# A change to a kernel

A Trainium2 kernel in raw Bass. Each change is traced through the code before it is run; then its result is given, and at the end why.

## The inputs

From the reference program:

~~~python
D_MODEL = 1024
BATCH = 1
SEQ = 512
DEPTH = 4
DEC_BATCH = 8
DEC_SEQ = 1
PAST_LEN = 4096
PAGE_SIZE = 128
N_MIXERS = 3
N_SCONV_LAYERS = (DEPTH + 2) // 3
N_RWKV_LAYERS = (DEPTH + 1) // 3
N_GLA_LAYERS = DEPTH // 3
CONV_W = 3
RMS_EPS = 1e-6
N_MOD = 6
RWKV_HEAD = 64
RWKV_HEADS = D_MODEL // RWKV_HEAD
RWKV_DECAY_LORA = 64
RWKV_A_LORA = 64
RWKV_GATE_LORA = 128
RWKV_GN_EPS = 64e-5
GLA_HEADS = 4
GLA_DK_TOTAL = D_MODEL // 2
GLA_DV_TOTAL = D_MODEL
GLA_DK = GLA_DK_TOTAL // GLA_HEADS
GLA_DV = GLA_DV_TOTAL // GLA_HEADS
GLA_GATE_RANK = 16
GLA_GATE_NORMALIZER = 16.0
GLA_CHUNK = 64
D_FF = ((8 * D_MODEL // 3 + 127) // 128) * 128
kernel_name = 'hybrid_sconv_rwkv7_gla_convffn_adaln_step'
~~~

The reference program's inputs, by name, type and shape:

~~~text
x_prompt: float32 [1, 512, 1024]
x_sample: float32 [8, 1, 1024]
state_conv_a: float32 [2, 8, 2, 1024]
state_shift_b: float32 [1, 8, 1024]
state_wkv_b: float32 [1, 8, 16, 64, 64]
state_gla_c: float32 [1, 8, 4, 128, 256]
state_conv_ffn: float32 [4, 8, 2, 2816]
c_prompt: float32 [1, 1024]
c_sample: float32 [8, 1024]
ada_w: float32 [4, 1024, 6144]
ada_b: float32 [4, 6144]
norm_g: float32 [4, 4, 1024]
sconv_w_in: float32 [2, 1024, 3072]
sconv_conv_w: float32 [2, 3, 1024]
sconv_w_out: float32 [2, 1024, 1024]
rwkv_mu: float32 [1, 6, 1024]
rwkv_w_rkv: float32 [1, 3, 1024, 1024]
rwkv_w0: float32 [1, 1024]
rwkv_w1: float32 [1, 1024, 64]
rwkv_w2: float32 [1, 64, 1024]
rwkv_a0: float32 [1, 1024]
rwkv_a1: float32 [1, 1024, 64]
rwkv_a2: float32 [1, 64, 1024]
rwkv_g1: float32 [1, 1024, 128]
rwkv_g2: float32 [1, 128, 1024]
rwkv_k_k: float32 [1, 1024]
rwkv_k_a: float32 [1, 1024]
rwkv_r_k: float32 [1, 16, 64]
rwkv_lnx_w: float32 [1, 1024]
rwkv_lnx_b: float32 [1, 1024]
rwkv_w_o: float32 [1, 1024, 1024]
gla_w_in: float32 [1, 1024, 3072]
gla_wa1: float32 [1, 1024, 16]
gla_wa2: float32 [1, 16, 512]
gla_ba: float32 [1, 512]
gla_onorm_g: float32 [1, 256]
gla_w_o: float32 [1, 1024, 1024]
ffn_w_up: float32 [4, 1024, 5632]
ffn_conv_w: float32 [4, 3, 2816]
ffn_conv_b: float32 [4, 2816]
ffn_w_down: float32 [4, 2816, 1024]
~~~

## The kernel

This version passes the check below. Parts that the changes do not touch are left out, as marked.

~~~python
import math
from contextlib import ExitStack
import concourse.bass as bass
from concourse import mybir
F32 = mybir.dt.float32
F32R = mybir.dt.float32r
ALU = mybir.AluOpType
ACT = mybir.ActivationFunctionType
AX = mybir.AxisListType
P = 128
D = 1024
TP = 512
NS = 8
T = TP + NS
HALF = T // 2
KT = D // P
# ... lines 17 to 49 left out
def trunk_kernel(nc, A, O, depth):
    ctx = ExitStack()
    with ctx:
# ... lines 53 to 217 left out
        bank = [ctx.enter_context(nc.psum_tensor(f"bank{i}", [P, 512], F32)) for i in range(8)]
# ... lines 219 to 235 left out
        tile_free = [sem(f"tile_free{i}") for i in range(2)]
# ... lines 237 to 288 left out
        gsq_done, gss_mm, gon_std, gon_done = sem("gsq_done"), sem("gss_mm"), sem("gon_std"), sem("gon_done")
# ... lines 290 to 314 left out
        rk_ready, bonus_mm, g_mm, gated, yhi_done, xy_ready = (sem("rk_ready"), sem("bonus_mm"), sem("g_mm"),
                                                               sem("gated"), sem("yhi_done"), sem("xy_ready"))
# ... lines 317 to 349 left out
        count = dict(blk=0, tile=0, unit=0, ada=GT, norm=0, split=0)
# ... lines 351 to 360 left out
        pre = 0
        for l in range(depth):
            mixer = l % 3
            norm("pre", l, mod=mod_m, group=2 * l, pre=pre, post=post, full=mixer == 1, half=2 * l + 1)
            count["split"] += 1
            pre += 1
            if mixer == 0:
                phase("sconv", l, KT // 2, 6, 6, 2, 6, pre=pre)
            elif mixer == 1:
                phase("rproj", l, 1, 28, 28, 0, GT, pre=pre)
                phase("rwkv", l, 0, 0, 0, 0, 0)
            else:
                phase("gproj", l, 1, 26, 26, 0, GT, pre=pre)
                phase("gla", l, 0, 0, 0, 0, 0)
            hid_x = mixer == 0
            phase("out", l, KT // 2, 2, 2, 0, 0, pre=pre,
                  x=((hid_hi, hid_lo, hid_ready, count["unit"] - KT), (u_hi, u_lo, xy_ready, 0),
                     (go_hi, go_lo, xy_ready, KT))[mixer],
                  proj=proj if hid_x else proj_b)
            norm("post", l, mod=mod_m, sub=1, post=post, proj=proj if hid_x else proj_b, half=2 * l + 2)
            post += 1
            norm("pre", l, mod=mod_f, group=2 * l + 1, pre=pre, post=post, full=False, half=2 * l + 2)
            count["split"] += 1
            pre += 1
            phase("up", l, FT // 2, 4, 4, 2, 0, pre=pre, up_unit=l * FT)
            phase("down", l, KT // 2, 6, 2, 0, 6 if l + 1 < depth else 0, proj=proj)
            norm("post", l, mod=mod_f, sub=3, post=post, proj=proj, half=2 * l + 3)
            post += 1
        NBLK, NUNIT = count["blk"], count["unit"]
        for p in plan:
            p["last"] = p["kind"] == "down" and p["l"] == depth - 1
        def tile_in(p, j):
            return p["tile"] // 2 + 3 + j // 2
        def halves(x, z):
            v = x.rearrange("p h (b t) -> p h b t", t=2 * z)
            return v[:, :, :, 0:z], v[:, :, :, z:2 * z]
        def head_banks(hd):
            i = 2 + 2 * (hd % 3)
            return bank[i], bank[i + 1]
        HALVES = 2 * depth
        def in_norms(h):
            return 2 <= h < HALVES
        def pair_of(p, slot):
            pair = slot + (KT // 2 if in_norms(p["ada"] // GT) else 0)
            return pair if pair < GT // 2 else None
        def raw_turn(h, pair):
            return pair if h == 1 else GT // 2 + (h - 2) * 9 + (pair - 3 if pair else 0)
        def ahead_of(h):
            return ahead["down" if h % 2 else 2 if h == 6 else 0]
        def prep_banks(k):
            i = 4 + 2 * (k % 2)
            return bank[i], bank[i + 1]
        def ada_group(p):
            return p["ada"] // GT
        block = ctx.enter_context(nc.Block())
        @block.sync
        def _(sp):
            for t in range(4):
                sp.dma_start(x_rows[:, t, :], A["x_prompt"][0, t * P:(t + 1) * P, :]).then_inc(rows_loaded, 16)
            def load_block(n, s, src, c0=0):
                sp.wait_ge(lo_done, n + 1)
                nk = src.shape[1]
                m = src.shape[2]
                sp.dma_start(w_raw[:, s, 0:nk, c0:c0 + m], src).then_inc(w_loaded[s], 16)
            def ada_columns(h, i):
                src = A["ada_w"][h // 2].rearrange("(k p) c -> p k c", p=P)
                c0 = (h % 2) * GT * P + i // KT * ADA_W
                return src[:, i % KT, c0:c0 + ADA_W]
            def load_ada_pair(h, pair):
# ... lines 430 to 449 left out
            for p in plan:
# ... lines 451 to 537 left out
                elif p["kind"] == "up":
                    w = A["ffn_w_up"][l].rearrange("(k p) c -> p k c", p=P)
                    st = A["state_conv_ffn"][l].rearrange("b r c -> (b r) c")
                    with sp.Fori(0, p["iters"]) as it:
# ... lines 542 to 585 left out
        def _(pool):
# ... lines 587 to 635 left out
            def low(n, s):
                pool.wait_ge(hi_done, n + 1)
                pool.tensor_tensor(w_lo[:, s, :, :], w_raw[:, s, :, :], w_hi[:, s, :, :].bitcast(F32),
                                   ALU.subtract).then_inc(lo_done, 1)
            def tails(q, e, ready):
                pool.wait_ge(ready, q + 1)
# ... lines 642 to 644 left out
            low(0, 0)
            for p in plan:
                n0, q0 = p["blk"], p["unit"]
                last = p["last"]
                if p["kind"] == "post" and n0 < NBLK or p["kind"] == "pre" and p["pre"] == 0:
                    low(n0 + 1, 1)
                elif p["kind"] == "sconv":
                    def conv_tile(it, e, ahead):
                        n, k = n0 + 6 * it + 3 * e, 3 * e
                        low(n + 2, k % 2)
                        low(n + 3, (k + 1) % 2)
                        tails(q0 + 2 * it + e, e, gate_ready)
                        if ahead:
                            low(n + 4, k % 2)
                    with pool.Fori(0, p["iters"] - 1) as it:
                        conv_tile(it, 0, True)
                        conv_tile(it, 1, True)
                    conv_tile(p["iters"] - 1, 0, True)
                    conv_tile(p["iters"] - 1, 1, False)
                elif p["kind"] == "rproj":
# ... lines 665 to 678 left out
                    low(n0 + 4, 0)
                    for i in range(2):
                        nb = n0 + 4 + KT * i
                        with pool.Fori(0, KT // 2) as it:
                            for e in range(2):
                                low(nb + 2 * it + e + 1, (e + 1) % 2)
                    def key_product(k):
                        pool.wait_ge(knorm_done, k + 2)
                        pool.wait_ge(kk_ready, k + 2)
                        pool.tensor_tensor(rw_k[:, k, :], rw_k[:, k, :], p_f[k % 2][:, :], ALU.mult).then_inc(keys_ready, 1)
                    for b in range(1, KT):
                        low(n0 + 20 + b, b % 2)
                        if b == KT - 2:
                            key_product(0)
                            key_product(1)
                    for k in range(2, KT):
                        key_product(k)
                elif p["kind"] == "gproj":
                    def level_args(lvl):
                        if lvl == 0:
                            pool.wait_ge(gargs_ready, G_SUM)
                        elif 2 <= lvl < NL - 1:
                            pool.wait_ge(glevel_mm, 2 * lvl)
                        elif lvl == NL - 1:
                            pool.wait_ge(g_turned, NGC)
                        z = G_LEVELS[lvl]
                        e0, e1 = halves(g_ex[2 if lvl == NL - 1 else lvl % 2][:, :, :], z)
                        G0, G1 = halves(g_G[:, :, :], z)
                        ref = G0[:, :, :, z - 1:z].to_broadcast([P, GH, TP // (2 * z), z])
                        pool.tensor_tensor(e1, G1, ref, ALU.subtract)
                        pool.tensor_tensor(e0, ref, G0, ALU.subtract).then_inc(g_pool_done, 1)
                    for b in range(2, 2 + GT):
                        low(n0 + b, b % 2)
                        lvl = {11: 0, 12: 1, 14: 2, 15: 3, 16: 4, 17: 5, 18: 6}.get(b)
                        if lvl is not None:
# ... lines 714 to 719 stand in the diff
                            pool.wait_ge(go_copied, 2 * c + g + 1)
                            ks, ts = slice(4 * g, 4 * g + 4), slice(c * GC, (c + 1) * GC)
                            pool.tensor_tensor(g_og[:, ks, ts], g_og[:, ks, ts], g_o[:, ks, ts], ALU.mult)\
                                .then_inc(g_pool_done, 1)
                    pool.wait_ge(go_copied, 2 * NGC + 1)
                    pool.tensor_tensor(g_og[:, :, TP:T], g_og[:, :, TP:T], g_o[:, :, TP:T], ALU.mult)\
                        .then_inc(g_pool_done, 1)
                    for k in range(KT):
                        pool.wait_ge(yhi_done, KT + k + 1)
                        pool.tensor_tensor(go_lo[:, k, :], prod[:, k % 2, :], go_hi[:, k, :].bitcast(F32),
                                           ALU.subtract).then_inc(xy_ready, 1)
                elif p["kind"] == "rwkv":
                    def masked(w, q, g, lvl):
                        if lvl:
                            pool.wait_ge(t1_mm, 10 * w + 2 * lvl + g - 1)
                        else:
                            pool.wait_ge(mmt_ready, 12 * w + g + 1)
                        m = head_up[:, lvl + 1, :].unsqueeze(1).to_broadcast([P, 2, HD])
                        pool.tensor_tensor(ct[:, 2 * g:2 * g + 2, :], sc[q][:, 2 * g:2 * g + 2, HD:2 * HD], m,
                                           ALU.mult).then_inc(ct_ready, 1)
                    with pool.Fori(0, NCH) as c:
                        for q in range(2):
                            for lvl in range(len(LEVELS)):
                                for g in range(2):
                                    masked(2 * c + q, q, g, lvl)
                    pool.wait_ge(bd_ready, 2 * NCH)
                    for k in range(KT):
                        pool.tensor_tensor(rw_r[:, k, :], rw_r[:, k, :], rw_k[:, k, :], ALU.mult).then_inc(rk_ready, 1)
                    for k in range(KT):
                        if k == 7:
                            low(n0, n0 % 2)
                        pool.wait_ge(yhi_done, k + 1)
# ... lines 752 to 758 stand in the diff
                    def hidden_tile(it, e, ahead):
                        tails(q0 + 2 * it + e, e, gate_ready)
                        low(n0 + 4 * it + 2 * e + 2, 0)
                        if ahead:
                            low(n0 + 4 * it + 2 * e + 3, 1)
                    with pool.Fori(0, p["iters"] - 1) as it:
                        hidden_tile(it, 0, True)
                        hidden_tile(it, 1, True)
                    hidden_tile(p["iters"] - 1, 0, True)
                    hidden_tile(p["iters"] - 1, 1, False)
                elif p["kind"] == "down":
                    iters = p["iters"] - last
                    if iters:
                        with pool.Fori(0, iters) as it:
                            for k in range(6):
                                low(n0 + 6 * it + k + 1, (k + 1) % 2)
                    if last:
                        for k in range(5):
                            low(n0 + 6 * iters + k + 1, (k + 1) % 2)
        @block.scalar
        def _(act):
            act.dma_start(c_rows[0:1, :], A["c_prompt"]).then_inc(rows_loaded, 16)
            act.dma_start(c_rows[1:NSEQ, :], A["c_sample"]).then_inc(rows_loaded, 16)
            act.dma_start(xs_rows[:, :], A["x_sample"].rearrange("b o d -> (b o) d")).then_inc(rows_loaded, 16)
            for g, r, k, ap in pieces:
                act.dma_start(vec_rows[r:r + k, g, :], ap).then_inc(vecs_loaded, 16)
            act.wait_ge(rows_loaded, 16 * NLOADS)
# ... lines 786 to 792 left out
            def high(n, s):
                act.wait_ge(w_loaded[s], 16 * half_of(n) + 16)
                act.wait_ge(block_done, n + 1)
                act.activation(w_hi[:, s, :, :], w_raw[:, s, :, :], ACT.Copy).then_inc(hi_done, 1)
# ... lines 797 to 825 left out
            high(0, 0)
# ... lines 827 to 843 left out
            for p in plan:
                l, n0, q0, t0 = p["l"], p["blk"], p["unit"], p["tile"]
                last = p["last"]
                if p["kind"] == "pre":
                    i = p["pre"]
# ... lines 849 to 857 left out
                    else:
                        half_of = lambda _n: n0 // 2
                        high(n0 + 1, 1)
                    for k in range(KT):
# ... lines 862 to 871 left out
                        if KT * p["split"] + k >= 2:
                            act.wait_ge(u_ready, KT * p["split"] + k - 1)
# ... lines 874 to 877 left out
                elif p["kind"] == "post":
                    act.wait_ge(ss_done, p["post"] + 1)
                    root()
                    if n0 < NBLK:
                        half_of = lambda _n: n0 // 2
                        high(n0 + 1, 1)
                elif p["kind"] == "sconv":
                    j = l // 3
                    def conv_tile(it, e, ahead):
# ... lines 887 to 892 left out
                        evacuate(None, k % 2, n, csb[:, e, :]).then_inc(tile_free[k % 2], 1)
                        for i in range(2, 4 + ahead):
                            half_of = lambda _n, i=i: n0 // 2 + 3 * it + (k + i) // 2
                            high(n + i, (k + i) % 2)
# ... lines 897 to 905 left out
                        conv_tile(it, 1, it < p["iters"] - 1)
                elif p["kind"] == "rproj":
# ... lines 908 to 925 left out
                    def rank_tile(s, dst):
                        act.wait_ge(block_done, n0 + 2 + s + 3)
                        act.activation(dst[:, 0:HALF], tile_ps[s][0][:, 0:HALF], ACT.Copy)
                        act.activation(dst[:, HALF:T], tile_ps[s][1][:, 0:HALF], ACT.Copy).then_inc(tile_free[s], 2)
# ... lines 930 to 968 left out
                    def prepare(b):
                        if b == 0:
                            act.wait_ge(block_done, n0 + 20 + 2)
                            for e in range(2):
                                act.wait_ge(tile_free[e], t0 // 2 + 10 + 1)
# ... lines 974 to 992 left out
                    for i, dst_slab in enumerate((rw_r, rw_k, rw_v)):
# ... lines 994 to 998 left out
                        for b in range(KT):
                            n, e = nb + b, b % 2
                            if not (i == 2 and b == KT - 1 or i == 0 and b == 0):
                                half_of = lambda _n: (n + 1) // 2
                                high(n + 1, (e + 1) % 2)
                            if i == 2:
                                prepare(b)
                            evacuate(None, e, n, dst_slab[:, b, :]).then_inc(tile_free[e], 1)
# ... lines 1007 to 1012 left out
                elif p["kind"] == "gproj":
                    def gate_rank(n, s):
                        act.wait_ge(block_done, n + 3)
                        act.activation(t_ga[:, s, 0:HALF], tile_ps[s][0][0:8, 0:HALF], ACT.Copy)
                        act.activation(t_ga[:, s, HALF:T], tile_ps[s][1][0:8, 0:HALF], ACT.Copy)\
                           .then_inc(tile_free[s], 1)
# ... lines 1019 to 1021 left out
                    high(n0 + 2, 0)
# ... lines 1023 to 1060 left out
                    for b in range(2, 2 + GT):
                        n, j = n0 + b, b - 2
                        if b < GT + 1:
                            half_of = lambda _n: (n + 1) // 2
                            high(n + 1, (b + 1) % 2)
                        if 3 <= b < 7:
                            gate_head(b - 3)
                        elif b == 7:
                            softplus()
                        elif b == 8:
                            decays()
                        elif b == 9:
                            tail_decays()
                        if 12 <= b < 16:
                            keys_out(b - 12)
                        elif 16 <= b < 24:
                            values_out(b - 16)
                        elif b == 24:
                            rows_out_of()
                        if 11 <= b < 18:
                            level_exp(b - 11)
                        if j == 2 * KT:
                            act.wait_ge(glevel_mm, 2 * (NL - 3) + 4)
                        elif j == 2 * KT + 4:
                            act.wait_ge(glevel_mm, 2 * (NL - 2) + 4)
                        evacuate(None, b % 2, n, g_in[:, j, :]).then_inc(tile_free[b % 2], 1)
                        if j % 2:
                            sums_behind(p, j // 2)
                elif p["kind"] == "gla":
                    for e in range(2):
                        act.wait_ge(tile_free[e], t0 // 2 + 1)
                    for half in range(2):
                        act.activation(g_og[:, 4 * half:4 * half + 4, :], g_og[:, 4 * half:4 * half + 4, :], ACT.Silu)\
# ... lines 1094 to 1099 stand in the diff
                            o = bank[g + 2 * (c % 2)][:, :]
                            act.activation(g_o[:, 4 * g:4 * g + 4, c * GC:(c + 1) * GC],
                                           o.rearrange("p (k t) -> p k t", k=4), ACT.Copy).then_inc(go_copied, 1)
                            if c:
                                act.wait_ge(gss_mm, 2 * (c - 1) + g + 1)
                            act.activation(sq[:, g, 0:512], o, ACT.Square).then_inc(gsq_done, 1)
                    act.wait_ge(gS_ready, NGC)
                    act.dma_start(O["gla_c_prompt"][0, 0].rearrange("h k v -> k h v"), g_S[NGC % 2][:, :, :])\
                       .then_inc(gS_out, 16)
                    act.wait_ge(gs_o_mm, 1)
                    act.activation(g_so, bank[7][:, 0:GDV], ACT.Copy).then_inc(gs_o_copied, 1)
                    act.wait_ge(gs_o_mm, 2)
                    turned = bank[7][:, GDV:2 * GDV].rearrange("p (two h c) -> p h two c", two=2, h=GH)[:, :, :, 0:NS]
                    act.activation(g_o[:, :, TP:T].rearrange("p (h two) s -> p h two s", two=2), turned, ACT.Copy)\
                       .then_inc(go_copied, 1)
                    act.activation(g_sqs.rearrange("p (h two s) -> p h two s", h=GH, two=2), turned, ACT.Square)\
                       .then_inc(gsq_done, 1)
                    act.wait_ge(gss_mm, GSS_ALL)
                    act.activation(std[:, 0:GC + NS], bank[6][:, 0:GC + NS], ACT.Sqrt,
                                   bias=eps_col[:, 0:1], scale=1.0 / GDV).then_inc(gon_std, 1)
                    for k in range(KT):
                        act.wait_ge(gon_done, k + 2)
                        act.activation(go_hi[:, k, :], prod[:, k % 2, :], ACT.Copy).then_inc(yhi_done, 1)
                elif p["kind"] == "rwkv":
                    def exponents(c, q):
                        src, b = rw_G[:, 4 * q:4 * q + 4, ds(HD * c, HD)], bd[q]
                        act.activation(b["Ep"][:, :, 1:HD + 1], src, ACT.Exp)
                        act.activation(b["Em"][:, :, :], src, ACT.Exp, scale=-1.0).then_inc(exp_done, 1)
                    for e in range(2):
                        act.wait_ge(tile_free[e], t0 // 2 + 1)
# ... lines 1130 to 1180 left out
                    act.activation(s_vec[:, 0:6, :], bank[6][:, 0:6 * HD].rearrange("p (j n) -> p j n", j=6), ACT.Copy)\
                       .then_inc(srow_copied, 1)
                    with act.Fori(0, NCH - 1) as c:
                        for q in range(2):
                            scan_step(c, q, True, True)
                    for q in range(2):
                        scan_step(NCH - 1, q, q == 0, False)
                    act.dma_start(g2[:, :], A["rwkv_g2"][0]).then_inc(g2_loaded, 16)
                    act.activation(warm[:, :], eps_col[:, :], ACT.Sqrt)
                    act.wait_ge(srow_turned, 2)
                    act.activation(rw_y[:, :, TP:T], bank[6][:, 0:KT * NS].rearrange("p (b k) -> p k b", k=KT),
                                   ACT.Copy).then_inc(srow_copied, 1)
                    act.wait_ge(srow_turned, 3)
                    act.activation(wkv_out[:, :, :], bank[7][:, :].rearrange("p (i t) -> p i t", i=KT), ACT.Copy)\
                       .then_inc(wkv_copied, 1)
                    for k in range(KT):
                        act.wait_ge(centred, max(k + 2, 3))
                        if k >= 2:
                            act.wait_ge(var_mm, k - 1)
                        act.activation(gn_tmp[:, k % 2, :], rw_y[:, k, :], ACT.Square).then_inc(csq_done, 1)
                    act.wait_ge(var_mm, KT)
                    act.activation(std[:, 0:TG], bank[4][:, 0:TG], ACT.Sqrt, bias=eps_gn[:, 0:1], scale=1.0 / HD)\
                       .then_inc(gstd_done, 1)
                    for k in range(KT):
                        act.wait_ge(gated, k + 1)
                        act.activation(u_hi[:, k, 0:TP], gated_sb[:, k % 2, 0:TP], ACT.Copy).then_inc(yhi_done, 1)
                    act.wait_ge(wkv_out_done, 32)
                    half_of = lambda _n: n0 // 2
# ... lines 1209 to 1225 stand in the diff
                    act.activation(warm[:, :], eps_col[:, :], ACT.Silu)
                    def hidden_tile(it, e, ahead):
                        nonlocal half_of
                        n, q, m = n0 + 4 * it + 2 * e, q0 + 2 * it + e, 2 * it + e
                        act.wait_ge(conv_done, q + 1)
                        act.wait_ge(tail_copied, q + 1)
                        place_state(q, e)
                        act.wait_ge(block_done, n + 3)
                        act.activation(gate[:, e, 2:2 + HALF], tile_ps[0][0][:, 0:HALF], ACT.Copy)
                        act.activation(gate[:, e, 2 + HALF:2 + TP], tile_ps[0][1][:, 0:TP - HALF], ACT.Copy)
                        act.activation(gate[:, e, TP + 4:GW:3], tile_ps[0][1][:, TP - HALF:HALF], ACT.Copy)\
                           .then_inc(gate_ready, 1)
                        act.wait_ge(gate_ready, q + 1)
                        act.sem_inc(tile_free[0], 1)
                        half_of = lambda _n: n0 // 2 + 2 * it + e + 1
                        high(n + 2, 0)
                        act.wait_ge(conv_done, q + 3)
                        act.activation(conv[:, e, 0:CWD], conv[:, e, 0:CWD], ACT.Silu,
                                       bias=vec("ffn_conv_b", l * FT + m)).then_inc(silu_done, 1)
                        if ahead:
                            high(n + 3, 1)
                        rows_to_dram(q, q0 // 2 + it, e,
                                     O["conv_ffn_prompt"][l, 0, :, ds(m * P, P)],
                                     O["conv_ffn_sample"][l, :, 1, ds(m * P, P)])
                    with act.Fori(0, p["iters"] - 1) as it:
                        hidden_tile(it, 0, True)
                        hidden_tile(it, 1, True)
                    hidden_tile(p["iters"] - 1, 0, True)
                    hidden_tile(p["iters"] - 1, 1, False)
                elif p["kind"] == "down":
                    act.activation(warm[:, :], eps_col[:, :], ACT.Sqrt)
                    def down(it, final):
                        for e in range(2):
                            for i in range(3):
# ... lines 1260 to 1262 left out
                                if not (final and last and k == 5):
                                    high(n0 + 6 * it + k + 1, (k + 1) % 2)
# ... lines 1265 to 1267 left out
                            if final and e:
                                square_last(e, n0 + 6 * it + 3 * e + 2, 2 * l + 1)
                            evacuate(None, e, n0 + 6 * it + 3 * e + 2, dst).then_inc(tile_free[e], 1)
# ... lines 1271 to 1281 left out
        def _(pe):
# ... lines 1283 to 1335 left out
            def gemm(n, s, slot, xh, xl, k0, nk, start, stop, ready=None, width=P, between=None):
                pe.wait_ge(hi_done, n + 1)
                for k in range(nk):
                    if ready is not None:
                        pe.wait_ge(ready[0], ready[1] + k + 1)
                    for i, x in enumerate((xh, xl)):
# ... lines 1342 to 1348 left out
                for k in range(nk):
                    for half in range(2):
                        mm = pe.matmul(tile_ps[slot][half][0:width, 0:HALF], w_lo[:, s, k, 0:width],
                                       xh[:, k0 + k, half * HALF:(half + 1) * HALF], start=False, stop=stop and k == nk - 1)
                return mm.then_inc(block_done, 1)
            def gemm_pair(n, pre, xh, xl, ready, hi=(uhi_done, None), weights=(w_hi, w_lo), start=True, stop=True):
                pe.wait_ge(hi_done, n + 2)
                pe.wait_ge(lo_done, n + 4)
                pe.wait_ge(us_ready, pre)
                for k in range(KT):
                    pe.wait_ge(hi[0], (ready[1] if hi[1] is None else hi[1]) + k + 1)
                    for s in range(2):
                        for i, w in enumerate(weights):
                            for half in range(2):
                                pe.matmul(tile_ps[s][half][:, 0:HALF], w[:, s, k, :],
                                          xh[:, k, half * HALF:(half + 1) * HALF],
                                          start=(start and k == 0 and i == 0), stop=False)
                    pe.wait_ge(ready[0], ready[1] + k + 1)
                    for s in range(2):
                        for half in range(2):
                            mm = pe.matmul(tile_ps[s][half][:, 0:HALF], weights[0][:, s, k, :],
                                           xl[:, k, half * HALF:(half + 1) * HALF], start=False,
                                           stop=(stop and k == KT - 1))
                        if k == KT - 1:
                            mm.then_inc(block_done, 1)
# ... lines 1374 to 1382 left out
            def token_sums(squares, first, final):
                for g in range(NG):
                    mm = pe.matmul(sums_ps[g * QUAD:(g + 1) * QUAD, 0:TG], ones[:, :], squares[:, g * TG:(g + 1) * TG],
                                   start=first, stop=final)
                return mm
            def group_sums(out, cols, squares, first, final):
                for g in range(NG):
                    mm = pe.matmul(out[g * QUAD:(g + 1) * QUAD, 0:TG], cols, squares[:, g * TG:(g + 1) * TG],
                                   start=first, stop=final)
# ... lines 1392 to 1443 left out
            for p in plan:
                l, n0, q0, a0, t0 = p["l"], p["blk"], p["unit"], p["ada"], p["tile"]
                if p["kind"] == "pre":
                    if p["pre"]:
                        statistics(p["pre"], p["half"])
# ... lines 1449 to 1459 left out
                elif p["kind"] == "sconv":
                    pe.wait_ge(mod_ready, ada_group(p))
                    pe.wait_ge(std_done, p["norm"])
                    def conv_tile(it, e, first=False):
                        q = q0 + 2 * it + e
                        turn_state(q, q0 // 2 + it, e)
                        for i in range(3):
                            k = 3 * e + i
                            if first and i == 0:
                                pe.wait_ge(tile_free[0], t0 // 2 + 1)
                                pe.wait_ge(tile_free[1], t0 // 2 + 1)
                                gemm_pair(n0, p["pre"], u_hi, u_lo, (u_ready, KT * (p["split"] - 1)))
                            elif not (first and i == 1):
                                pe.wait_ge(tile_free[k % 2], t0 // 2 + 3 * it + k // 2 + 1)
# ... lines 1474 to 1481 left out
                elif p["kind"] == "rproj":
# ... lines 1483 to 1488 left out
                    for e in range(2):
                        pe.wait_ge(tile_free[e], t0 // 2 + 1)
                    gemm_pair(n0, p["pre"], xb_hi, xb_lo, (u_ready, KT * (p["split"] - 1)), stop=False)
                    pe.wait_ge(usb_done, KT * p["pre"])
# ... lines 1493 to 1497 left out
                    gemm_pair(n0 + 2, p["pre"], u_hi, u_lo, (x_ready, 0), (xhi_done, 0), (dw_hi, dw_lo), start=False)
# ... lines 1499 to 1540 left out
                    for i in range(3):
                        x = (xb_hi, xb_lo) if i % 2 == 0 else (u_hi, u_lo)
                        nb, tb = n0 + 4 + KT * i, t0 + 4 + KT * i
                        for it in range(KT // 2):
                            for e in range(2):
                                pe.wait_ge(tile_free[e], tb // 2 + it + 1)
                                if i == it == 0:
                                    if e:
                                        gemm_pair(nb, p["pre"], xb_hi, xb_lo, (x_ready, KT), (xhi_done, KT))
# ... lines 1550 to 1556 left out
                elif p["kind"] == "gproj":
                    pe.wait_ge(mod_ready, ada_group(p))
                    for k in range(2):
                        pe.wait_ge(tile_free[k], t0 // 2 + 1)
                        gemm(n0 + k, k, k, u_hi, u_lo, 0, KT, True, True,
                             (u_ready, KT * (p["split"] - 1)) if k == 0 else None, width=8)
                    def tile_here(j):
                        pe.wait_ge(tile_free[j % 2], tile_in(p, j))
                    def gate_mm(k):
                        if k:
                            pe.wait_ge(ggate_done, k)
                        else:
                            pe.wait_ge(wa2_loaded, 16)
                            pe.wait_ge(tile_free[1], t0 // 2 + 2)
# ... lines 1571 to 1627 left out
                    for b in range(2, 2 + GT):
                        j = b - 2
                        pe.wait_ge(tile_free[b % 2], t0 // 2 + 2 + j // 2)
# ... lines 1631 to 1646 left out
                elif p["kind"] == "gla":
# ... lines 1648 to 1678 left out
                    for e in range(2):
                        pe.wait_ge(tile_free[e], t0 // 2 + 1)
# ... lines 1681 to 1686 left out
                    outputs(1)
                    pe.wait_ge(mod_ready, 2 * l + 2)
                    chunk_sums(0)
                    state_mm(2)
                    outputs(2)
                    chunk_sums(1)
                    state_mm(3)
                    outputs(3)
                    chunk_sums(2)
                    pe.wait_ge(gsample_ready, G_QD)
                    pe.wait_ge(gS_loaded, 32)
                    pe.matmul(bank[7][:, 0:GDV], g_diag[:, :], g_rows[:, P:3 * P], start=True, stop=False)
                    for b in range(NS):
                        for hd in range(GH):
                            mm = pe.matmul(bank[7][hd * QUAD:hd * QUAD + NS, 0:GDV], g_qd[:, hd, b * NS:(b + 1) * NS],
                                           g_sS[:, b * GH + hd, :], start=False, stop=(b == NS - 1))
                    mm.then_inc(gs_o_mm, 1)
                    chunk_sums(3)
                    pe.wait_ge(gs_o_copied, 1)
                    for half in range(2):
                        mm = pe.transpose(bank[7][:, GDV + half * P:GDV + (half + 1) * P], g_so[:, half * P:(half + 1) * P],
                                          ident[:, :])
                    mm.then_inc(gs_o_mm, 1)
                    pe.wait_ge(gsq_done, GSQ_ALL)
                    for k in range(KT):
                        c0 = QUAD - 1 - k // 2
                        for g in range(NG):
                            mm = pe.matmul(bank[6][g * QUAD:(g + 1) * QUAD, GC:GC + NS], tile_cols[:, c0:c0 + QUAD],
                                           g_sqs[:, k * NS:(k + 1) * NS], start=(k == 0), stop=(k == KT - 1))
                    mm.then_inc(gss_mm, 1)
                    for hd in range(GH):
                        pe.wait_ge(gon_done, 3 if hd == 3 else 1)
                        for c in range(NGC):
                            n = GC if c < NGC - 1 else GC + NS
                            left, right = head_banks(hd)
                            o = left[:, c * GC:c * GC + n] if c < NGC - 1 else right[:, 0:n]
                            r = c * QUAD + hd
                            mm = pe.matmul(o, ident[:, r:r + 1].to_broadcast([P, P]), rstd[:, 0:n], start=True, stop=True)
                        mm.then_inc(gss_mm, 1)
                elif p["kind"] == "rwkv":
                    pe.wait_ge(consts_ready, 4)
                    for e in range(2):
                        pe.wait_ge(tile_free[e], t0 // 2 + 1)
                    pe.wait_ge(kk_ready, KT + 1)
                    heads = [slice(hh * HD, (hh + 1) * HD) for hh in range(2)]
                    def both(out, left, right, start=True, stop=True):
                        for rs in heads:
                            mm = pe.matmul(out(rs), left(rs), right(rs), start=start, stop=stop)
                        return mm
                    def scores_among(w, q, i):
                        b, o = bd[q], bank[4 + (i + 1) % 4]
                        if i == 0:
                            pe.wait_ge(bd_ready, w + 1)
                        both(lambda rs: o[rs, 0:HD], lambda rs: b["ZR"][rs, i, 0:HD], lambda rs: b["B"][rs, i, :])
                        both(lambda rs: o[rs, HD:3 * HD], lambda rs: b["B"][rs, i, :], lambda rs: b["ZR"][rs, i, :])
                    def scores_of_keys(w, q, i):
                        b, o = bd[q], bank[4 + (i + 1) % 4]
                        both(lambda rs: o[rs, 3 * HD:5 * HD], lambda rs: b["K"][rs, i, :],
                             lambda rs: b["ZR"][rs, i, :]).then_inc(sc_done, 1)
                    def turn(src, bk):
                        for i in range(4):
                            mm = both(lambda rs: bank[bk][rs, i * HD:(i + 1) * HD], lambda rs: src(rs, i),
# ... lines 1749 to 1906 left out
                    spread_sample()
                    pe.wait_ge(g2_loaded, 16)
                    pe.wait_ge(ynorm_done, KT + 1)
                    for k in range(KT):
                        c0 = (3 * KT + k) * NS
                        pe.matmul(bank[5][:, c0:c0 + NS], g2[:, k * P:(k + 1) * P], t_g[:, TP:T], start=True, stop=True)
                    pe.wait_ge(wkv_copied, 1)
                    for k in range(KT):
                        if k >= 2:
                            pe.wait_ge(gated, k - 1)
                        pe.matmul(bank[6 + k % 2][:, :], g2[:, k * P:(k + 1) * P], t_g[:, 0:TP], start=True, stop=True)\
                          .then_inc(g_mm, 1)
                        if k + 2 < KT:
                            spread_tile(k + 2)
                elif p["kind"] == "out":
                    xh, xl, ready, r0 = p["x"]
                    def out_block(it, e):
                        pe.wait_ge(tile_free[e], t0 // 2 + it + 1)
                        gemm(n0 + 2 * it + e, e, e, xh, xl, 0, KT, True, True, (ready, r0) if e == 0 else None)
                    def sample_products(r):
                        if r:
                            pe.wait_ge(gs_ready, r)
                        else:
                            pe.wait_ge(gsample_ready, G_KZ)
                        for b in (2 * r, 2 * r + 1):
                            for hd in range(GH):
                                rs = slice(hd * QUAD, hd * QUAD + NS)
                                mm = pe.matmul(bank[4 + hd][:, (b % 2) * GDV:(b % 2 + 1) * GDV], g_kz[rs, b, :],
# ... lines 1935 to 1944 stand in the diff
                                out_block(it, e)
                elif p["kind"] == "up":
                    pe.wait_ge(std_done, p["norm"])
                    def hidden_tile(it, e, first=False):
                        q = q0 + 2 * it + e
                        turn_state(q, q0 // 2 + it, e)
                        if first:
                            pe.wait_ge(tile_free[0], t0 // 2 + 1)
                            pe.wait_ge(tile_free[1], t0 // 2 + 1)
                            gemm_pair(n0, p["pre"], u_hi, u_lo, (u_ready, KT * (p["split"] - 1)))
                        else:
                            for part in range(2):
                                pe.wait_ge(tile_free[part], t0 // 2 + 2 * it + e + 1)
                                gemm(n0 + 4 * it + 2 * e + part, part, part, u_hi, u_lo, 0, KT, True, True)
                        turn_tail(q, e)
                    hidden_tile(0, 0, True)
                    hidden_tile(0, 1)
                    with pe.Fori(1, p["iters"]) as it:
                        for e in range(2):
                            hidden_tile(it, e)
                elif p["kind"] == "down":
                    if l + 1 < depth:
                        pe.wait_ge(mod_ready, ada_group(p))
                    def down_pair(it):
                        for e in range(2):
                            pe.wait_ge(tile_free[e], t0 // 2 + it + 1)
                            for i, (k0, nk) in enumerate(DOWN_K):
                                k = 3 * e + i
# ... lines 1973 to 1991 left out
        def _(dve):
# ... lines 1993 to 2011 left out
            for s in (small_copied, tile_free[0], tile_free[1]):
# ... lines 2013 to 2061 left out
            def times_tile(e, slot, t_after):
                dve.tensor_tensor(prod[:, e, 0:HALF], conv[:, e, 0:HALF], tile_ps[slot][0][:, 0:HALF], ALU.mult)
                dve.tensor_tensor(prod[:, e, HALF:TP], conv[:, e, HALF:TP], tile_ps[slot][1][:, 0:TP - HALF], ALU.mult)
                dve.tensor_tensor(prod[:, e, TP:T], conv[:, e, TP + 2:CWD:3], tile_ps[slot][1][:, TP - HALF:HALF],
                                  ALU.mult).then_inc(tile_free[slot], 1)
                dve.wait_ge(tile_free[slot], t_after)
# ... lines 2068 to 2079 left out
            for p in plan:
                l, n0, q0, a0, t0 = p["l"], p["blk"], p["unit"], p["ada"], p["tile"]
                if p["kind"] == "pre":
                    i, mod = p["pre"], p["mod"]
# ... lines 2084 to 2099 left out
                    xh, xl = (xb_hi, xb_lo) if p["full"] else (u_hi, u_lo)
# ... lines 2101 to 2105 left out
                    link(dve.tensor_copy(xh[:, :, TP:T], s8[:, 0]))
                    dve.tensor_tensor(xl[:, :, TP:T], s8[:, 0], xh[:, :, TP:T].bitcast(F32), ALU.subtract)\
                       .then_inc(us_ready, 1)
                    for k in range(KT):
# ... lines 2110 to 2113 left out
                        dve.tensor_tensor(xl[:, k, 0:TP], x, xh[:, k, 0:TP].bitcast(F32),
# ... lines 2115 to 2132 left out
                elif p["kind"] == "sconv":
                    j = l // 3
                    b, s, PER = base[0], step[0], 2 * 3
                    with dve.Fori(0, p["iters"]) as it:
                        loop_steps(PER, it)
                        for e in range(2):
                            q, m, n, k = q0 + 2 * it + e, 2 * it + e, n0 + 6 * it + 3 * e, 3 * e
                            dve.wait_ge(tile_free[k % 2], t0 // 2 + 3 * it + k // 2 + 2)
# ... lines 2141 to 2149 left out
                            dve.sem_inc(tile_free[sl], 1)
                            conv3(q, e, "sconv_conv_w", j * 3 * KT, m, KT)
                            dve.wait_ge(block_done, n + 5)
                            times_tile(e, k % 2, t0 // 2 + 3 * it + (k + 2) // 2 + 2)
# ... lines 2154 to 2157 left out
                elif p["kind"] == "rproj":
# ... lines 2159 to 2161 left out
                    dve.wait_ge(usb_done, KT * p["pre"])
# ... lines 2163 to 2207 left out
                elif p["kind"] == "gproj":
                    def tile_here(j):
                        dve.wait_ge(tile_free[j % 2], tile_in(p, j))
# ... lines 2211 to 2286 left out
                elif p["kind"] == "gla":
# ... lines 2288 to 2308 left out
                    dve.reciprocal(rstd[:, 0:GC + NS], std[:, 0:GC + NS]).then_inc(gon_done, 1)
                    dve.wait_ge(g_pool_done, GP_CHUNKS)
                    for k in range(KT):
# ... lines 2312 to 2318 left out
                        ins.then_inc(gon_done, 1)
                    dve.wait_ge(yhi_done, 2 * KT)
                    link(dve.memset(gate[:, :, 0:2], 0.0))
                elif p["kind"] == "rwkv":
# ... lines 2323 to 2431 left out
                    with dve.Fori(0, NCH - 1) as c:
# ... lines 2433 to 2502 left out
                elif p["kind"] == "up":
                    b, s, PER = base[0], step[0], 2 * 3
                    with dve.Fori(0, p["iters"]) as it:
                        loop_steps(PER, it)
                        for e in range(2):
# ... lines 2508 to 2512 left out
                            times_tile(e, 1, t0 // 2 + 2 * it + e + 2)
# ... lines 2514 to 2516 left out
                elif p["kind"] in ("out", "down"):
# ... lines 2518 to 2521 left out
                    def square(it, e):
                        dve.wait_ge(tile_free[e], t0 // 2 + it + 2)
# ... lines 2524 to 2539 left out
                    else:
                        with dve.Fori(0, p["iters"] - 1) as it:
# ... lines 2542 to 2581 left out
~~~

## The check

Each version is built for the chip and then run in the instruction-level simulator with its race detector on. The run must end, and the outputs must be finite and agree with the reference within bounds. A version can fail by a data race, a semaphore race, a deadlock, NaN or inf, wrong values, a read of memory that it has not written, or a refusal by the build. The simulator fills memory that was never written with NaN and refuses most reads of bytes that still belong to an earlier tile. The race detector takes semaphore waits and drains, with what follows from them, as order. Queue order serves between TensorE's matmuls and transposes, except in the row-tile case below; on another engine it does not order a compute instruction's write after an earlier compute instruction's read, whatever the distance. It also counts as data races, when nothing orders them, two engines on one PSUM bank and 32-partition quadrant, reads included; two matmuls from different row tiles of one tiling mode into one bank and quadrant; and two Pool instructions in which different Q7 cores both read or both write the same 16 partitions, the cores being counted from each operand's start partition. A wait on an engine's compute instruction covers its earlier compute instructions. Most reads of SBUF or PSUM bytes last written under another tensor's name are refused, padding included.

## Change 1, to the kernel above

~~~diff
--- before.py
+++ after.py
@@ -714,6 +714,7 @@
                             level_args(lvl)
                 elif p["kind"] == "gla":
                     low(n0, 0)
+                    low(n0 + 1, 1)
                     pool.wait_ge(gsilu_done, 2)
                     for c in range(NGC):
                         for g in range(2):
@@ -752,7 +753,9 @@
                         pool.tensor_tensor(u_lo[:, k, 0:TP], gated_sb[:, k % 2, 0:TP], u_hi[:, k, 0:TP].bitcast(F32),
                                            ALU.subtract).then_inc(xy_ready, 1)
                 elif p["kind"] == "out":
-                    with pool.Fori(0, p["iters"]) as it:
+                    if p["l"] % 3 == 2:
+                        low(n0 + 2, 0)
+                    with pool.Fori(p["l"] % 3 // 2, p["iters"]) as it:
                         for e in range(2):
                             low(n0 + 2 * it + e + 1, (e + 1) % 2)
                 elif p["kind"] == "up":
@@ -1094,6 +1097,7 @@
                            .then_inc(gsilu_done, 1)
                     half_of = lambda _n: n0 // 2
                     high(n0, 0)
+                    high(n0 + 1, 1)
                     for c in range(NGC):
                         for g in range(2):
                             act.wait_ge(go_mm, 2 * c + g + 1)
@@ -1209,17 +1213,20 @@
                     high(n0, n0 % 2)
                 elif p["kind"] == "out":
                     act.activation(warm[:, :], eps_col[:, :], ACT.Sqrt)
-                    def out_pair(it, final):
+                    def out_pair(it, final, split=False):
                         for e in range(2):
                             n = n0 + 2 * it + e
                             nonlocal half_of
                             half_of = lambda _n, e=e: n0 // 2 + it + (e + 1) // 2
-                            high(n + 1, (e + 1) % 2)
+                            if not split or e:
+                                high(n + 1, (e + 1) % 2)
                             if final and e:
                                 square_last(e, n, 2 * l)
                             dst = p["proj"][:, ds(2 * it + e, 1), :].rearrange("p a t -> p (a t)")
                             evacuate(None, e, n, dst).then_inc(tile_free[e], 1)
-                    with act.Fori(0, p["iters"] - 1) as it:
+                    if l % 3 == 2:
+                        out_pair(0, False, True)
+                    with act.Fori(l % 3 // 2, p["iters"] - 1) as it:
                         out_pair(it, False)
                     out_pair(p["iters"] - 1, True)
                 elif p["kind"] == "up":
@@ -1935,10 +1942,15 @@
                                                g_rows[rs, P:3 * P], start=True, stop=True)
                         mm.then_inc(gkv_mm, 1)
                     if l % 3 == 2:
-                        for b in range(2 * p["iters"]):
+                        for e in range(2):
+                            pe.wait_ge(tile_free[e], t0 // 2 + 1)
+                        pe.wait_ge(gon_done, 1 + KT // 2)
+                        gemm_pair(n0, p["pre"], xh, xl, (ready, r0), (yhi_done, r0))
+                        sample_products(0)
+                        for b in range(2, 2 * p["iters"]):
                             out_block(b // 2, b % 2)
-                            if b < NS // 2:
-                                sample_products(b)
+                            if b <= NS // 2:
+                                sample_products(b - 1)
                     else:
                         with pe.Fori(0, p["iters"]) as it:
                             for e in range(2):
~~~

### Trace

1. The hunks, in order.
 - Pool, gla: adds `low(n0 + 1, 1)` (w_raw, w_hi and w_lo slot 1; hi_done, lo_done).
 - Pool, out: when l % 3 == 2, adds `low(n0 + 2, 0)` and starts the loop at 1.
 - ACT, gla: adds `high(n0 + 1, 1)` (w_loaded[1], block_done, hi_done).
 - ACT, out: peels trip 0 of the gla layer without its first `high`; the loop starts at `l % 3 // 2`.
 - PE, out: blocks n0 and n0+1 become one `gemm_pair` over both tile slots (four PSUM banks), behind waits on tile_free and `gon_done >= 1 + KT // 2`. The calls of sample_products move.

2. Pool's block sequence. In gla: n0, n0+1. In out: n0+2, then trips 1 to 3 give n0+3, n0+4; n0+5, n0+6; n0+7, n0+8. The old order was n0 in gla, then n0+1 to n0+8. The set is the same, each block once, with slots alternating 0, 1, 0. For the other layers `p["l"] % 3 // 2` is 0 and the old loop stands. Closed.

3. ACT's block sequence. gla: n0, n0+1. The split trip skips `high(n0 + 1, ...)` at e=0, evacuates n0, does `high(n0 + 2, 0)` at e=1 and evacuates n0+1. The loop runs 1 to 2 and the final call is trip 3. Each block appears once, up to n0+8. half_of for n0+1 was `n0 // 2 + 0 + (0 + 1) // 2`, that is n0//2, and in gla it is `n0 // 2`; these are the same. Closed.

4. Semaphore offsets. `load_block` waits `lo_done >= n + 1` before overwriting the slot of n-2, so lo_done carries an offset of 2 and low(n) leaves n+3. `high` waits `block_done >= n + 1` in the same way, so block n leaves n+3. hi_done has no offset, since `low` waits `hi_done >= n + 1`. gemm_pair waits `hi_done >= n0 + 2` (high of n0+1) and `lo_done >= n0 + 4` (low of n0+1). Both are now made in gla, before out. Had they stayed in out, ACT's high(n0+1) would still have come before its evacuation, so no cycle arises from this either.

5. Could `high(n0 + 1, 1)` in gla hang? It needs `block_done >= n0 + 2`, which is block n0-1, the last of gproj, and w_loaded[1]. The load needs `lo_done >= n0 + 2`, low of n0-1, which is also in gproj. Where SP issues that load relative to its other waits is in lines left out; nothing printed makes a cycle.

6. Operands of gemm_pair. For mixer 2 the tuple is `(go_hi, go_lo, xy_ready, KT)`, so r0 = 8. The hi wait is yhi_done >= 8 + k + 1, against ACT writing `go_hi[:, k, :]` after which yhi_done reaches KT + k + 1. The lo wait is xy_ready >= 8 + k + 1, against Pool's go_lo increments in gla, which follow the eight of rwkv. `us_ready >= p["pre"]` was met by the preceding pre phases. All 520 columns of go_hi and go_lo are written, since prod is read with `:`. Two block_done increments come from the two slots, as the two gemms gave. Closed.

7. sample_products. Before: r = 0, 1, 2, 3 after b = 0 to 3. Now: 0 after the pair, then b = 2, 3, 4 give r = 1, 2, 3, since `b <= NS // 2` is b <= 4. Its banks are `bank[4 + hd]`, 4 to 7. They were head banks in gla, but the pair has by then waited for xy_ready 16, which follows every DVE product. Closed.

8. Which banks does the pair write? Each slot has two halves of HALF = 260 fp32 columns. Two halves make 520, more than the 512 of one bank, so each half has its own bank and two slots take four. The definition of tile_ps is left out. But sample_products uses banks 4 to 7 with start=True between tile blocks whose results are still awaiting evacuation, and ACT and PE of gla wait on both tile_free semaphores before using banks 0 to 3 (`bank[g + 2 * (c % 2)]`). The slots are therefore banks 0 to 3, and the pair writes all four.

9. Who still uses banks 0 to 3 at the end of gla? `head_banks(hd)` gives `2 + 2 * (hd % 3)`: hd 0 banks 2, 3; hd 1 banks 4, 5; hd 2 banks 6, 7; hd 3 banks 2, 3 again. PE spreads rstd into them by `pe.matmul(o, ident..., rstd...)`, waiting `gon_done >= 3` for hd 3. gon_done is 1 after the reciprocal and k+2 after DVE product k, so 3 means products 0 and 1, the readers of head 0, are done. Two k values belong to each head, which fits GDV = 256 = 2 x 128. The DVE product lines are left out, but this wait fixes which product frees which head: head 3 in banks 2, 3 is read by k = 6 and 7, ending at gon_done = 9.

10. What does the new wait give? `1 + KT // 2` = 5: products 0 to 3, that is heads 0 and 1. Head 3's values in banks 2 and 3 have not been covered. Does another wait before the pair's first matmul cover them? hi_done and lo_done concern weights from gla's start; tile_free >= t0//2 + 1 is the same value gla itself waited for, as gla adds no tiles; us_ready is old; yhi_done >= KT + 1 and gon_done >= 5 speak of k = 0 to 3. None reaches k = 6 or 7.

11. The old code by contrast: block n0 used slot 0 alone while its k loop waited on xy_ready up to 16. Block n0+1 in slot 1 was issued only after that, so products 6 and 7 had finished. In gemm_pair the loop over s is inside k: at k = 0 both slots get their start=True matmuls, before the k = 1 waits. The order that protected banks 2 and 3 is gone.

12. A schedule: DVE finishes product 3, gon_done = 5, and PE passes. ACT's yhi_done for k = 0 is already there, since prod has two slots. PE writes 260 columns of banks 2 and 3 on all quadrants, while DVE has products 4 to 7 ahead, each paced by the release of prod by ACT and Pool. DVE then reads banks 2 and 3 for k = 6, 7 with no order against the PE write. That is a cross-engine race on the same bytes, and a bank and quadrant conflict too; the Trainium skill on PSUM says the hardware neither arbitrates nor stalls there, and asks for guards by bank and quadrant.

13. Could this instead be a deadlock? DVE's later products need ACT, Pool and prod, none of which wait for the pair. PE at k = 6 waits for products that do arrive, with wrong contents. The run proceeds, and head 3's normalisation is spoiled as a consequence.

14. Weighing: block counts, slots, semaphore values and operands agree. The fault is the unordered write of banks 2 and 3 against DVE's reads of head 3, present on every schedule because gon_done = 5 cannot imply 9. Wrong values would follow, but the race detector meets the access pair first. The forecast is a data race.

Verdict before the run: it fails with a data race (chance of passing: 4 in 100).

### Result

The version failed with a data race.

~~~text
PsumBankConflict: PSUM bank conflict (core 0): DVE READ(bank2) and the earlier PE WRITE(bank2) both use PSUM bank 2, partitions 0-31, and nothing orders them: the earlier instruction is PE instruction #16284 and engine DVE is only synchronized with PE instructions through #16249.
Prior Instruction I-19958 :  PE Matmult out=[dt.float32@bank2_set:[[512, 128], [1, 260]]] in=[dt.float32r@go_lo_146_set+1040:[[4160, 128], [1, 260]], dt.float32r@w_hi_56_set+1280:[[2048, 128], [1, 128]]] start_tensor_calc=False stop_tensor_calc=False tile_size=(128, 128) tile_position=(0, 0) 
Current Instruction I-27877 : DVE TensorScalarPtr wait:S[xy_ready]>=13 out=[dt.float32@prod_72_set:[[1040, 128], [1, 384]]] in=[dt.float32@g_in_143_set+11440:[[12480, 128], [1, 384]], dt.float32@vecs_59_set+828:[[896, 128], [1, 1]], dt.float32@bank2_set:[[512, 128], [1, 384]]] op0=AluOpType.mult reverse0=False op1=AluOpType.mult reverse1=False apply_transpose=False is_tensor_scalar_addr=False is_scalar_tensor_tensor=True is_tensor_tensor_scan=False negate_second_output=False 
~~~

## Trying a fix

Steps 9 to 12 found this. PE #16284 is the pair's slot 1 matmul at k = 2 (`w_hi` +1280, `go_lo` +1040); the DVE read is product k = 6 (`g_in` +11440). Value 5 covers products 0 to 3; this repair supplies 9.

~~~diff
--- before.py
+++ after.py
@@ -1945,5 +1945,5 @@
                         for e in range(2):
                             pe.wait_ge(tile_free[e], t0 // 2 + 1)
-                        pe.wait_ge(gon_done, 1 + KT // 2)
+                        pe.wait_ge(gon_done, 1 + KT)
                         gemm_pair(n0, p["pre"], xh, xl, (ready, r0), (yhi_done, r0))
                         sample_products(0)
~~~

`gon_done` reaches 9 only with product k = 7, the last reader of banks 2 and 3, so every write of the pair then follows it. DVE's products wait for ACT and Pool, and neither waits for the pair, so no cycle is added. The pair and the early weight splits stay. The remaining risk is the moved `sample_products` against DVE lines of the out phase that are left out; it looks small. Chance of passing: 88 in 100.

The patched version passed the check.

The run confirms that `gon_done` at 9 before the pair orders its writes to banks 2 and 3 after DVE's last product, and that the moved `sample_products` neither race nor hang in the simulator; the patched version was not run on a chip. The patch cures the fault. It gives up the pair's overlap with products 4 to 7 and keeps the rest. The wait also holds back slot 0, whose banks 0 and 1 head 3 does not use. `head_banks`, which puts head 3 on tile banks, is another place to mend.

## Why change 1 failed

The deciding rule is that two engines may not use one PSUM bank and quadrant with nothing ordering them; it is in the check, the message and the Trainium skill's PSUM page. Before the change, block n0+1 followed `out_block` of n0, whose waits reached `xy_ready` 16. By that page colliding reads mostly return wrong data, and the pair overwrites head 3's spread rstd, so results on a chip can be wrong too.

The trace in hindsight. The forecast of a data race was right. Steps 9 to 11 decided it, and they hold.

Step 8 inferred the tile banks with `tile_ps` left out; the message confirms bank2 for slot 1. Step 9 inferred the product-to-head map from a wait; the message confirms that k = 6 reads bank2. Step 5 left open SP's load of n0+1; the patched version keeps that early `high` and passes, so it does not hang in the simulator. The wrong values foreseen in steps 13 and 14 were not shown by a run. No second fault appeared.

To carry over. When two blocks that ran one after the other are merged into one interleaved matmul group, list every PSUM bank of both and check that the waits before the first matmul into each bank cover that bank's last reader, because the waits inside the first block's k loop no longer protect the second slot.
